# A change to a kernel

A Trainium2 kernel in Tile. Each change is traced through the code before it is run; then its result is given, and at the end why.

## The inputs

From the reference program:

~~~python
D_MODEL = 1024
BATCH = 1
SEQ = 128
DEPTH = 2
DEC_BATCH = 1
DEC_SEQ = 256
PAST_LEN = 128
GRID_W = 64
HEAD_DIM = 64
WIDTH_A = D_MODEL // 2
N_HEADS_A = WIDTH_A // HEAD_DIM
WIDTH_B = D_MODEL // 4
N_GROUPS_B = 4
GROUP_B = WIDTH_B // N_GROUPS_B
WIDTH_C = D_MODEL // 4
N_GROUPS_C = 4
GROUP_C = WIDTH_C // N_GROUPS_C
CHUNK = 128
MIX_WIDTH = WIDTH_A + WIDTH_B + WIDTH_C
PROJ_WIDTH = 3 * WIDTH_A + WIDTH_B + 2 * WIDTH_C
WIN_ROWS_MAX = 8
WIN_COLS = 16
D_FF = ((8 * D_MODEL // 3 + 127) // 128) * 128
N_SUB = 3
EPS = 1e-6
NEG = -1e30
kernel_name = 'hybrid_natten_fnet_gmlp_diffusion_step'
_first_inputs = setup_inputs
_narrow_inputs = setup_inputs
~~~

The reference program's inputs, by name, type and shape:

~~~text
x_prompt: float32 [1, 128, 1024]
x_sample: float32 [1, 256, 1024]
cache_k: float32 [1, 2, 128, 8, 64]
cache_v: float32 [1, 2, 128, 8, 64]
c: float32 [1, 1024]
c_ctx: float32 [1024]
ada_w: float32 [2, 1024, 9216]
ada_b: float32 [2, 9216]
norm_pre: float32 [2, 3, 1024]
norm_post: float32 [2, 3, 1024]
ffn_w_in: float32 [2, 2, 1024, 5632]
ffn_w_out: float32 [2, 2, 2816, 1024]
w_in: float32 [2, 1024, 2304]
w_out: float32 [2, 1024, 1024]
rpb: float32 [2, 8, 15, 31]
gmlp_norm: float32 [2, 4, 64]
gmlp_w: float32 [2, 4, 128, 128]
gmlp_b: float32 [2, 4, 128]
~~~

## The kernel

This version passes the check below.

~~~python
import numpy as np
import concourse.bass as bass
from concourse import mybir
F32 = mybir.dt.float32
F32R = mybir.dt.float32r
AF = mybir.ActivationFunctionType
ALU = mybir.AluOpType
AX = mybir.AxisListType
PSUM = bass.MemoryType.PSUM
P = 128
D = 1024
KT = D // P
LAYERS = 2
TP = 128
TS = 256
T = TP + TS
FF = 2816
FT = FF // P
HEADS = 8
HD = 64
EPS = 1e-6
BIG = 1e30
RANGES = ((0, 0, TP), (1, TP, T))
def fragment(ap, dims, offset=0):
    return bass.AP(tensor=ap.tensor, offset=ap.offset + offset, ap=dims)
HOLD = 5
ADA = 3
AHEAD = 3
GROUP = 4
BY_PE = (0, 1, 3, 5, 7)
def model(nc, tc, a, o):
    from contextlib import ExitStack
    ctx = ExitStack()
    pool = lambda name, bufs=1, **kw: ctx.enter_context(tc.tile_pool(name=name, bufs=bufs, **kw))
    cst = pool("cst")
    wp = pool("wp", 2)
    tp = pool("tp", 2)
    act = pool("act")
    pm = pool("pm", 6, space=PSUM)
    px = pool("px", 2, space=PSUM)
    ctx.enter_context(tc.manual_schedule())
    def load(name, shape, where=cst):
        t = where.tile(shape, F32, name="c_" + name)
        nc.sync.dma_start(out=t, in_=a[name])
        return t
    ones = cst.tile([P, P], F32, name="ones")
    nc.vector.memset(ones, 1.0)
    ccol = load("ccol", [P, KT, 2])
    nc.scalar.activation(ccol, ccol, AF.Silu)
    cb = cst.tile([P, 2, D], F32, name="cb")
    for j in range(2):
        nc.sync.dma_start(out=cb[:, j, :], in_=fragment(a["crow"], [[0, P], [1, D]], j * D))
        nc.scalar.activation(cb[:, j, :], cb[:, j, :], AF.Silu)
    adab = load("ada_b", [P, LAYERS, 9, KT])
    npre = load("norm_pre", [P, LAYERS * 3, KT])
    x = cst.tile([P, KT, T], F32, name="x")
    zero = cst.tile([P, P], F32, name="zero")
    nc.vector.memset(zero, 0.0)
    eps = cst.tile([P, 2], F32, name="eps")
    nc.vector.memset(eps[:, 0:1], EPS)
    nc.vector.memset(eps[:, 1:2], EPS * EPS)
    junk = cst.tile([P, D], F32, name="junk")
    warm = cst.tile([P, 1], F32, name="warm")
    mods = {(l, b): cst.tile([P, KT, 2], F32, name=f"mod{l}_{b}") for l in range(LAYERS) for b in range(9)}
    def ada_load(key, where=wp, **kw):
        l, b, f = key
        w = where.tile([P, D], F32, name="adaw", **(kw or dict(tag="ada", bufs=ADA)))
        nc.sync.dma_start(out=w, in_=a["ada_w"][l, b * KT + f])
        return key, w
    def ada_tail(key, w):
        l, b, f = key
        s = tp.tile([P, 1], F32, tag="s1", name="s1")
        nc.scalar.activation(w, w, AF.Copy, accum_out=s)
        nc.gpsimd.tensor_tensor(out=mods[l, b][:, f, 1:2], in0=s, in1=adab[:, l, b, f:f + 1], op=ALU.add)
    def ada_sum(key, w, share, ctxs=(0, 1)):
        l, b, f = key
        m = mods[l, b]
        for j in [0] if share else ctxs:
            nc.vector.tensor_tensor_reduce(
                out=junk, in0=w, in1=cb[:, j, :], scale=1.0, scalar=adab[:, l, b, f:f + 1],
                op0=ALU.mult, op1=ALU.add, accum_out=m[:, f, j:j + 1])
        if share:
            nc.gpsimd.tensor_tensor(out=w, in0=w, in1=cb[:, 1, :], op=ALU.mult)
    order = [(l, b, f) for l in range(LAYERS) for b in range(9) for f in range(KT)]
    order = [t for t in order if t[0] or t[1] > 1]
    coming, summing, owed, done = [], [], [0], set()
    def need(l, b):
        while (l, b) > (0, 1) and not all((l, b, f) in done for f in range(KT)):
            print("late", l, b)
            ada_some(1)
    def ada_more(n):
        for _ in range(n):
            if order:
                coming.append(ada_load(order.pop(0)))
    def ada_some(n):
        for t in summing:
            ada_tail(*t)
            done.add(t[0])
        owed[0] += n
        n = min(owed[0], 2, len(coming))
        owed[0] -= n
        begin, summing[:] = coming[:n], coming[:n]
        for t in begin:
            coming.remove(t)
            ada_sum(*t, True)
        ada_more(ADA - len(coming) - len(summing))
    def split(hi, lo, src, eng=None):
        nc.scalar.copy(hi, src)
        (eng or nc.vector).tensor_tensor(out=lo, in0=src, in1=hi, op=ALU.subtract)
    stream = []
    for l in range(LAYERS):
        for i in range(2):
            for m in range(FT):
                stream += [(a["ffn_w_in"][l, i, m], D), (a["ffn_w_in"][l, i, FT + m], D)]
            for m in range(KT):
                w = a["ffn_w_out"][l, i, m]
                stream += [(w[:, :1024], 1024), (w[:, 1024:2048], 1024), (w[:, 2048:], 768)]
            if i == 0:
                stream += [(a["w_in"][l, m], D) for m in range(18)] + [(a["w_out"][l, m], D) for m in range(KT)]
    raws, parts_of, at = [], [], [0]
    def load_to(n):
        for src, w in stream[len(raws):n]:
            raw = wp.tile([P, 1024], F32, tag="raw", bufs=AHEAD, name="raw")
            nc.sync.dma_start(out=raw[:, :w], in_=src)
            raws.append(raw)
    def split_to(n, eng=None):
        for i in range(len(parts_of), min(n, len(stream))):
            w = stream[i][1]
            hi = wp.tile([P, 1024], F32R, tag="whi", bufs=HOLD, name="whi")
            lo = wp.tile([P, 1024], F32R, tag="wlo", bufs=HOLD, name="wlo")
            split(hi[:, :w], lo[:, :w], raws[i][:, :w], eng)
            parts_of.append((hi, lo))
            load_to(i + 1 + AHEAD)
    def take(n=1):
        at[0] += n
        split_to(at[0] - n + HOLD)
        return parts_of[at[0] - n:at[0]]
    def mm3(ps, whi, wlo, hhi, hlo, start, stop):
        nc.tensor.matmul(ps, whi, hhi, start=start, stop=False)
        nc.tensor.matmul(ps, whi, hlo, start=False, stop=False)
        nc.tensor.matmul(ps, wlo, hhi, start=False, stop=stop)
    def bank(where=None):
        where = where or pm
        return where.tile([P, 512], F32, tag="mm" if where is pm else "px", name="ps")
    def products(ps, w, parts, ks, first=0, last=None, base=0):
        last = len(parts) - 1 if last is None else last
        whi, wlo = w
        for k in ks:
            s = slice((k - base) * P, (k - base + 1) * P)
            mm3(ps, whi[:, s], wlo[:, s], *parts[k], k == first, k == last)
    def bc(col, n):
        return col.unsqueeze(2).to_broadcast([P, col.shape[1], n])
    def sumsq(ps, sq, start, stop):
        nc.tensor.matmul(ps, ones, sq, start=start, stop=stop)
    def small(name):
        return tp.tile([P, T], F32, tag=name, bufs=1, name=name)
    class Enter:
        def __init__(self, l, s, post):
            self.l, self.s, self.post = l, s, post
            self.A = tp.tile([P, KT, 2], F32, tag="A", name="A")
        def gain(self, k):
            l, s = self.l, self.s
            need(l, 3 * s + 1)
            nc.vector.scalar_tensor_tensor(
                out=self.A[:, k, :], in0=mods[l, 3 * s + 1][:, k, :], scalar=1.0,
                in1=bc(npre[:, l * 3 + s, k], 2), op0=ALU.add, op1=ALU.mult)
        def columns_high(self, k):
            nc.scalar.copy(self.hhi[:, k, T:], mods[self.l, 3 * self.s][:, k, :])
        def columns_low(self, k):
            nc.vector.tensor_tensor(out=self.hlo[:, k, T:], in0=mods[self.l, 3 * self.s][:, k, :],
                                    in1=self.hhi[:, k, T:], op=ALU.subtract)
        def high(self, k):
            for j, b, e in RANGES:
                nc.scalar.activation(self.hhi[:, k, b:e], x[:, k, b:e], AF.Copy, scale=self.A[:, k, j:j + 1])
        def low(self, k):
            for j, b, e in RANGES:
                nc.vector.scalar_tensor_tensor(
                    out=self.hlo[:, k, b:e], in0=x[:, k, b:e], scalar=self.A[:, k, j:j + 1],
                    in1=self.hhi[:, k, b:e], op0=ALU.mult, op1=ALU.subtract)
        def square(self, k):
            if k == 0:
                self.acc = small("accx")
                nc.scalar.activation(self.acc, x[:, k, :], AF.Square)
            else:
                sq = tp.tile([P, T], F32, tag="sq", name="sqx")
                nc.scalar.activation(sq, x[:, k, :], AF.Square)
                nc.gpsimd.tensor_tensor(out=self.acc, in0=self.acc, in1=sq, op=ALU.add)
        def update(self, k, step=None):
            post = self.post
            if step != 1:
                nc.vector.tensor_tensor(out=x[:, k, :], in0=x[:, k, :], in1=post.sy, op=ALU.mult)
            if step != 0:
                nc.vector.tensor_tensor(out=x[:, k, :], in0=x[:, k, :], in1=post.yg[:, k, :], op=ALU.add)
        def factor(self):
            ps = bank(px)[:, :T]
            sumsq(ps, self.acc, True, True)
            r = self.r
            if self.post is None:
                nc.scalar.activation(r, ps, AF.Sqrt, scale=1.0 / D, bias=eps[:, 0:1])
            else:
                nc.vector.scalar_tensor_tensor(out=r, in0=ps, scalar=1.0 / D, in1=r, op0=ALU.mult, op1=ALU.add)
                nc.scalar.activation(r, r, AF.Sqrt)
            nc.vector.reciprocal(r, r)
        def group(self):
            post = self.post
            self.r = small("r")
            self.hhi = act.tile([P, KT, T + 2], F32R, tag="hhi", name="hhi")
            self.hlo = act.tile([P, KT, T + 2], F32R, tag="hlo", name="hlo")
            self.parts = [(self.hhi[:, k, :], self.hlo[:, k, :]) for k in range(KT)]
            if post is None:
                at[0] += GROUP
                ps = [bank() for _ in range(GROUP)]
                with tc.tile_pool(name="st", bufs=1) as sp:
                    tiles = []
                    for f in range(KT):
                        scale = ada_load((0, 1, f), sp, tag="scale", bufs=8)
                        if f in BY_PE:
                            shift = sp.tile([P, KT, P], F32, tag="shift", bufs=8, name="adas")
                            nc.sync.dma_start(out=shift, in_=a["ada_s"][BY_PE.index(f)])
                        else:
                            shift = ada_load((0, 0, f), sp, tag="shift", bufs=8)
                        tiles.append((scale, shift))
                        nc.sync.dma_start(out=x[:, f, :], in_=a["x"][:, f, :])
                        if f < AHEAD:
                            load_to(f + 1)
                    sums = {}
                    def shifts(f):
                        if f in BY_PE:
                            sums[f] = bank(px)[:, 0:2]
                            for k in range(KT):
                                nc.tensor.matmul(sums[f], tiles[f][1][:, k, :], ccol[:, k, :],
                                                 start=k == 0, stop=k == KT - 1)
                    def second(f):
                        fs = slice(f, f + 1)
                        self.low(f)
                        if f in BY_PE:
                            nc.vector.tensor_tensor(out=mods[0, 0][:, f, :], in0=sums[f],
                                                    in1=adab[:, 0, 0, fs].to_broadcast([P, 2]), op=ALU.add)
                        else:
                            ada_tail(*tiles[f][1])
                        self.columns_high(fs)
                        self.columns_low(fs)
                    def group(f):
                        for g in range(min(f + 1, GROUP)):
                            for k in (range(f + 1) if g == f else [f]):
                                products(ps[g][:, :T + 2], parts_of[g], self.parts, [k])
                    shifts(0)
                    shifts(1)
                    for f in range(KT):
                        fs = slice(f, f + 1)
                        self.square(f)
                        split_to(f + 1 if f < 5 else 5, nc.gpsimd)
                        ada_sum(*tiles[f][0], False, [0])
                        if f:
                            second(f - 1)
                        if f not in BY_PE:
                            ada_sum(*tiles[f][1], True)
                        ada_sum(*tiles[f][0], False, [1])
                        self.gain(fs)
                        self.high(f)
                        if f:
                            group(f - 1)
                        if f + 2 < KT:
                            shifts(f + 2)
                    second(KT - 1)
                    self.factor()
                    group(KT - 1)
                ada_more(ADA)
            else:
                w = parts_of[at[0]:at[0] + GROUP]
                at[0] += GROUP
                ps = [bank() for _ in range(GROUP)]
                self.columns_high(slice(0, KT))
                post.std()
                self.update(0)
                self.high(0)
                self.columns_low(slice(0, KT))
                for k in range(KT):
                    if k + 1 < KT:
                        self.update(k + 1, 0)
                    self.low(k)
                    if k + 1 < KT:
                        self.update(k + 1, 1)
                    self.square(k)
                    if k + 1 < KT:
                        self.high(k + 1)
                    if k == 1:
                        split_to(at[0] + 1, nc.gpsimd)
                    if k == 3:
                        nc.scalar.activation(self.r, post.ps, AF.Identity, scale=EPS / D, bias=eps[:, 1:2])
                    for g in range(GROUP):
                        products(ps[g][:, :T + 2], w[g], self.parts, [k])
                        if k == KT - 1:
                            if g == 1:
                                self.factor()
                            if g < 2:
                                split_to(at[0] + 2 + g)
            return ps
        def restore(self):
            post = self.post
            if post is not None:
                nc.vector.reciprocal(post.sy, post.sy)
                for k in range(KT):
                    nc.gpsimd.tensor_tensor(out=x[:, k, :], in0=x[:, k, :], in1=post.sy, op=ALU.mult)
        def biased(self, ps):
            t = tp.tile([P, T], F32, tag="t", bufs=3, name="t")
            b = tp.tile([P, 2], F32, tag="b", bufs=4, name="b")
            nc.vector.tensor_copy(b, ps[:, T:T + 2])
            nc.vector.tensor_tensor(out=t, in0=ps[:, :T], in1=self.r, op=ALU.mult)
            return t, b
    class Post:
        def __init__(self, l, s):
            need(l, 3 * s + 2)
            self.gg = tp.tile([P, KT, 2], F32, tag="gg", name="gg")
            nc.vector.scalar_tensor_tensor(
                out=self.gg, in0=mods[l, 3 * s + 2], scalar=(1.0 if s == 1 else 0.5),
                in1=bc(npost[:, l * 3 + s, :], 2), op0=ALU.mult, op1=ALU.mult)
            self.yg = act.tile([P, KT, T], F32, tag="yg", name="yg")
            self.acc = small("accy")
        def add(self, m, y):
            if m == 0:
                nc.scalar.activation(self.acc, y, AF.Square)
                nc.scalar.activation(warm, self.acc[:, 0:1], AF.Sqrt)
            else:
                sq = tp.tile([P, T], F32, tag="sq", name="sqy")
                nc.scalar.activation(sq, y, AF.Square)
                if m < KT - 1:
                    nc.gpsimd.tensor_tensor(out=self.acc, in0=self.acc, in1=sq, op=ALU.add)
                else:
                    sumsq(self.ps, sq, False, True)
            for j, b, e in RANGES:
                if m < KT - 1:
                    nc.scalar.activation(self.yg[:, m, b:e], y[:, b:e], AF.Copy, scale=self.gg[:, m, j:j + 1])
                else:
                    nc.vector.tensor_scalar_mul(self.yg[:, m, b:e], y[:, b:e], self.gg[:, m, j:j + 1])
        def most(self):
            self.ps = bank(px)[:, :T]
            sumsq(self.ps, self.acc, True, False)
        def std(self):
            self.sy = small("sy")
            nc.scalar.activation(self.sy, self.ps, AF.Sqrt, scale=1.0 / D, bias=eps[:, 0:1])
        def finish(self):
            self.std()
            r = self.sy
            nc.vector.reciprocal(r, r)
            for m in range(KT):
                t = tp.tile([P, T], F32, tag="t", bufs=3, name="t")
                eng = nc.gpsimd if m % 3 == 2 else nc.vector
                eng.tensor_tensor(out=t, in0=self.yg[:, m, :], in1=r, op=ALU.mult)
                eng.tensor_tensor(out=x[:, m, :], in0=x[:, m, :], in1=t, op=ALU.add)
                nc.sync.dma_start(out=o["y"][:, m, :], in_=x[:, m, :])
    def spread(n, i, of):
        return n * (i + 1) // of - n * i // of
    def ffn(l, s, post, ada_in, ada_out, enter, after):
        ps = enter.group()
        with tc.tile_pool(name="ff", bufs=1) as fp:
            ahi = fp.tile([P, FT, T], F32R, name="ahi")
            alo = fp.tile([P, FT, T], F32R, name="alo")
            def leave(m, pg, pu):
                t, bg = enter.biased(pg)
                for j, b, e in RANGES:
                    nc.scalar.activation(t[:, b:e], t[:, b:e], AF.Silu, bias=bg[:, j:j + 1])
                up, bu = enter.biased(pu)
                for j, b, e in RANGES:
                    nc.vector.scalar_tensor_tensor(
                        out=up[:, b:e], in0=up[:, b:e], scalar=bu[:, j:j + 1], in1=t[:, b:e],
                        op0=ALU.add, op1=ALU.mult)
                split(ahi[:, m, :], alo[:, m, :], up, nc.gpsimd)
            pairs = [(0, ps[0], ps[1]), (1, ps[2], ps[3])]
            leave(*pairs[0])
            split_to(at[0] + HOLD - 1)
            for m in range(2, FT):
                leave(*pairs[-1])
                for _ in range(2):
                    w, = take()
                    p = bank()
                    products(p[:, :T + 2], w, enter.parts, range(KT))
                    ps.append(p)
                pairs.append((m, ps[-2], ps[-1]))
                if m == 2:
                    enter.restore()
                ada_some(spread(ada_in, m - 2, FT - 2))
            leave(*pairs[-1])
            parts = [(ahi[:, k, :], alo[:, k, :]) for k in range(FT)]
            post = Post(l, s)
            last = None
            for m in range(KT):
                p = bank()[:, :T]
                for c, (b, e) in enumerate(((0, 8), (8, 16), (16, 22))):
                    w, = take()
                    if c == 1 and m == KT - 1:
                        post.most()
                    products(p, w, parts, range(b, e), base=b)
                    if c == 0 and last is not None:
                        post.add(m - 1, last)
                    if c < 2 and m < KT - 1:
                        ada_some(spread(ada_out, m * 2 + c, 2 * KT - 2))
                last = p
                if m == KT - 2:
                    after()
            post.add(KT - 1, last)
        return post
    def mix(l, post, enter, after):
        ps = enter.group()
        with tc.tile_pool(name="mx", bufs=1) as mp, tc.tile_pool(name="m2", bufs=2) as m2:
            qk = act.tile([P, 8, T], F32, tag="yg", name="qk")
            dft_c = load("dft_c", [P, 2 * P], mp)
            cmask = load("cmask", [P, 2, 64], mp)
            ck = mp.tile([P, 4, P], F32, name="ck")
            nc.sync.dma_start(out=ck, in_=a["cache_k"][l])
            cv = mp.tile([P, 512], F32, name="cv")
            nc.sync.dma_start(out=cv, in_=a["cache_v"][l])
            gw = mp.tile([P, 4, P], F32, name="gw")
            nc.sync.dma_start(out=gw, in_=a["gmlp_w"][l])
            gb = mp.tile([P, 2, P], F32, name="gb")
            for g in range(4):
                nc.sync.dma_start(
                    out=gb[64 * (g % 2):64 * (g % 2) + 64, g // 2, :],
                    in_=fragment(a["gmlp_b"], [[0, 64], [1, P]], (l * 4 + g) * P))
            dft_s = load("dft_s", [P, 2, 2 * TS], mp)
            dft_p = load("dft_p", [P, 2 * TP], mp)
            ut = mp.tile([P, 2, T], F32, name="ut")
            v = mp.tile([P, 3, 512], F32, name="v")
            gv = mp.tile([P, 3, 256], F32, name="gv")
            f1 = mp.tile([P, 3, 2, 2 * P], F32, name="f1")
            ahi = mp.tile([P, 4, T], F32R, name="ahi")
            alo = mp.tile([P, 4, T], F32R, name="alo")
            def bias_of(h):
                raw = m2.tile([P, 6, 64], F32, tag="rpb", name="rpb")
                for half in range(2):
                    nc.sync.dma_start(
                        out=raw[64 * half:64 * half + 64],
                        in_=fragment(a["rpb"], [[1, 64], [31, 6], [1, 64]],
                                     (l * HEADS + h) * 465 + (5 - half) * 31 - 48))
                bias = m2.tile([P, 6, 64], F32, tag="bias", name="bias")
                nc.gpsimd.tensor_tensor(
                    out=bias, in0=raw[:, :, ::-1],
                    in1=cmask[:, 0:1, :].to_broadcast([P, 6, 64]), op=ALU.mult)
                nc.gpsimd.tensor_tensor(
                    out=bias, in0=bias,
                    in1=cmask[:, 1:2, :].to_broadcast([P, 6, 64]), op=ALU.add)
                return bias
            def project():
                w, = take()
                p = bank()
                products(p[:, :T + 2], w, enter.parts, range(KT))
                return p
            def leave(p, out, func):
                t, b = enter.biased(p)
                out = t if out is None else out
                for j, c, e in RANGES:
                    nc.scalar.activation(out[:, c:e], t[:, c:e], func, bias=b[:, j:j + 1])
                return out
            def turn(t):
                ps = bank(px)[:, :T].rearrange("p (t c) -> p t c", t=3)
                for i in range(3):
                    nc.tensor.transpose(ps[:, i, :], t[:, i * P:i * P + P], ident)
                return ps
            GELU, SAME = AF.Gelu_apprx_tanh, AF.Identity
            def channels(c, t):
                for i in range(3):
                    p = bank(px)[:, :2 * P]
                    nc.tensor.matmul(p, t[:, i * P:i * P + P], dft_c, start=True, stop=True)
                    (nc.scalar.copy if i % 2 else nc.vector.tensor_copy)(f1[:, i, c, :], p)
            def normalise():
                g3 = gv.rearrange("p t (g c) -> p (t g) c", g=4)
                mu = m2.tile([P, 12], F32, tag="mu", name="mu")
                var = m2.tile([P, 12], F32, tag="var", name="var")
                nc.vector.tensor_reduce(out=mu, in_=g3, axis=AX.X, op=ALU.add)
                nc.vector.tensor_scalar_mul(mu, mu, 1.0 / HD)
                nc.vector.tensor_tensor(out=g3, in0=g3, in1=bc(mu, HD), op=ALU.subtract)
                gsq = m2.tile([P, 12, HD], F32, tag="pt", name="gsq")
                nc.gpsimd.tensor_tensor(out=gsq, in0=g3, in1=g3, op=ALU.mult)
                nc.vector.tensor_reduce(out=var, in_=gsq, axis=AX.X, op=ALU.add)
                nc.scalar.activation(var, var, AF.Sqrt, scale=1.0 / HD, bias=eps[:, 0:1])
                nc.vector.reciprocal(var, var)
                nc.vector.tensor_tensor(out=g3, in0=g3, in1=bc(var, HD), op=ALU.mult)
            pf0 = project()
            g0 = leave(ps[0], None, GELU)
            g1 = leave(ps[1], None, GELU)
            pf1 = project()
            leave(ps[2], ut[:, 0, :], GELU)
            leave(ps[3], ut[:, 1, :], GELU)
            pk = project()
            nc.scalar.copy(gv[:, :, 0:P], turn(g0))
            nc.scalar.copy(gv[:, :, P:], turn(g1))
            t0 = leave(pf0, None, SAME)
            pq = project()
            channels(0, t0)
            t1 = leave(pf1, None, SAME)
            leave(pk, qk[:, 4, :], SAME)
            normalise()
            bias = [bias_of(0), bias_of(1)]
            pv = project()
            channels(1, t1)
            leave(pq, qk[:, 0, :], SAME)
            enter.restore()
            class Pair:
                def __init__(self, hp):
                    self.hp, self.units, self.pt = hp, {}, {}
                def scores(self, e, t):
                    hp = self.hp
                    rows = slice(64 * e, 64 * e + 64)
                    q = qk[rows, hp, TP + P * t:TP + P * t + P]
                    ps = bank()
                    nc.tensor.matmul(ps[:, :TS], q, qk[rows, 4 + hp, TP:], start=True, stop=True)
                    nc.tensor.matmul(ps[:, TS:T], q, ck[rows, hp, :], start=True, stop=True)
                    if t == 0:
                        nc.tensor.matmul(ps[:, T:], qk[rows, hp, :TP], qk[rows, 4 + hp, :TP], start=True, stop=True)
                    self.units[e, t] = ps
                def softmax(self, e):
                    bias = self.bias[e]
                    ts = []
                    for t in range(2):
                        ps = self.units[e, t]
                        p = m2.tile([P, 512], F32, tag="p", bufs=3, name="p")
                        st = m2.tile([P, 8], F32, tag="st", bufs=3, name="st")
                        ts.append((p, st))
                        nc.vector.tensor_tensor_reduce(
                            out=p[:, :TS], in0=ps[:, :TS], in1=bias[:, 2 - 2 * t:6 - 2 * t, :], scale=-0.125,
                            scalar=3e38, op0=ALU.add, op1=ALU.min, accum_out=st[:, 0:1])
                        nc.vector.tensor_tensor_reduce(
                            out=p[:, TS:T], in0=ps[:, TS:T], in1=zero, scale=-0.125,
                            scalar=st[:, 0:1], op0=ALU.add, op1=ALU.min, accum_out=st[:, 1:2])
                        nc.scalar.activation(p[:, :T], p[:, :T], AF.Exp, scale=-1.0, bias=st[:, 1:2],
                                             accum_out=st[:, 3:4])
                        if t == 0:
                            nc.vector.tensor_tensor_reduce(
                                out=p[:, T:], in0=ps[:, T:], in1=zero, scale=-0.125,
                                scalar=3e38, op0=ALU.add, op1=ALU.min, accum_out=st[:, 2:3])
                            nc.scalar.activation(p[:, T:], p[:, T:], AF.Exp, scale=-1.0, bias=st[:, 2:3],
                                                 accum_out=st[:, 4:5])
                    for t, (p, st) in enumerate(ts):
                        nc.vector.reciprocal(st[:, 5:7 - t], st[:, 3:5 - t])
                        nc.vector.tensor_scalar_mul(p[:, :T], p[:, :T], st[:, 5:6])
                        if t == 0:
                            nc.vector.tensor_scalar_mul(p[:, T:], p[:, T:], st[:, 6:7])
                        self.units[e, t] = p
                def flip(self, e, t):
                    p = self.units[e, t]
                    n = 512 - t * P
                    ptp = bank(px)[:, :n]
                    for c in range(n // P):
                        cs = slice(c * P, c * P + P)
                        nc.tensor.transpose(ptp[:, cs], p[:, cs], ident)
                    if t == 0:
                        self.pt[e] = m2.tile([P, 7, P], F32, tag="pt", name="pt")
                    pt = self.pt[e]
                    nc.scalar.copy(pt[:, t:6:2, :], ptp[:, :T].rearrange("p (c q) -> p c q", c=3))
                    if t == 0:
                        nc.scalar.copy(pt[:, 6, :], ptp[:, T:])
                def values(self, e):
                    if e == 0:
                        self.oacc = bank()[:, :T]
                    rows = slice(64 * e, 64 * e + 64)
                    h = 2 * self.hp + e
                    vs = slice(64 * h, 64 * h + 64)
                    pt, oacc = self.pt[e], self.oacc
                    for c in range(3):
                        vv = v[:, 1 + c, vs] if c < 2 else cv[:, vs]
                        nc.tensor.matmul(oacc[rows, TP:], vv, pt[:, 2 * c:2 * c + 2, :], start=c == 0, stop=c == 2)
                    nc.tensor.matmul(oacc[rows, :TP], v[:, 0, vs], pt[:, 6, :], start=True, stop=True)
                    if e == 1:
                        split(ahi[:, self.hp, :], alo[:, self.hp, :], oacc)
            def tokens(c):
                ps = bank()
                for i in range(4):
                    t, n = i // 2, i % 2
                    nc.tensor.matmul(ps[:, TP:T], f1[:, 1 + t, c, n * P:n * P + P], dft_s[:, t, n * TS:n * TS + TS],
                                     start=i == 0, stop=i == 3)
                for n in range(2):
                    nc.tensor.matmul(ps[:, :TP], f1[:, 0, c, n * P:n * P + P], dft_p[:, n * TP:n * TP + TP],
                                     start=n == 0, stop=n == 1)
                split(ohi[:, c, :], olo[:, c, :], ps[:, :T])
            def gate(c):
                ps = bank()[:, :T]
                for t in range(3):
                    for e in range(2):
                        g = 2 * c + e
                        nc.tensor.matmul(ps[64 * e:64 * e + 64, t * P:t * P + P], gv[:, t, 64 * g:64 * g + 64],
                                         gw[:, g, :], start=True, stop=True)
                sp = m2.tile([P, T], F32, tag="sp", bufs=1, name="sp")
                nc.vector.scalar_tensor_tensor(
                    out=sp.rearrange("p (t q) -> p t q", t=3), in0=ps.rearrange("p (t q) -> p t q", t=3),
                    scalar=gn[:, l, c:c + 1], in1=gb[:, c:c + 1, :].to_broadcast([P, 3, P]),
                    op0=ALU.mult, op1=ALU.add)
                nc.vector.tensor_tensor(out=sp, in0=sp, in1=ut[:, c, :], op=ALU.mult)
                split(ohi[:, 2 + c, :], olo[:, 2 + c, :], sp)
            pair = None
            post = None
            outs = []
            for hp in range(4):
                more = hp < 3
                before, pair = pair, Pair(hp)
                pair.bias = bias
                if before is not None:
                    before.values(1)
                pair.scores(0, 0)
                pair.scores(0, 1)
                tv = leave(pv, None, SAME)
                pair.softmax(0)
                if more:
                    pk = project()
                else:
                    nc.sync.dma_start(out=o["nk"][l], in_=qk[:, 4:8, 0:TP])
                    ohi = act.tile([P, 4, T], F32R, tag="hhi", name="ohi")
                    olo = act.tile([P, 4, T], F32R, tag="hlo", name="olo")
                    halves = [(h[:, k, :], g[:, k, :]) for h, g in ((ohi, olo), (ahi, alo)) for k in range(4)]
                    tokens(0)
                    gate(0)
                    tokens(1)
                    gate(1)
                nc.scalar.copy(v[:, :, hp * P:hp * P + P], turn(tv))
                pair.flip(0, 0)
                pair.scores(1, 0)
                pair.scores(1, 1)
                pair.flip(0, 1)
                pair.softmax(1)
                if more:
                    leave(pk, qk[:, 5 + hp, :], SAME)
                    bias = [bias_of(2 * hp + 2), bias_of(2 * hp + 3)]
                    pq = project()
                else:
                    w3 = take(3)
                    p = bank()[:, :T]
                    products(p, w3[0], halves, range(7))
                    outs.append(p)
                pair.values(0)
                pair.flip(1, 0)
                pair.flip(1, 1)
                if more:
                    leave(pq, qk[:, 1 + hp, :], SAME)
                    pv = project()
                else:
                    p = bank()[:, :T]
                    products(p, w3[1], halves, range(7))
                    outs.append(p)
            nc.sync.dma_start(out=o["nv"][l], in_=v[:, 0, :])
            pair.values(1)
            post = Post(l, 1)
            p = bank()[:, :T]
            products(p, w3[2], halves, range(7))
            outs.append(p)
            for i, p in enumerate(outs):
                products(p, w3[i], halves, [7])
            for m in range(3, KT):
                w, = take()
                p = bank()[:, :T]
                products(p, w, halves, range(2))
                for i in range(3) if m == 3 else [m - 1]:
                    post.add(i, outs[i])
                products(p, w, halves, range(2, 5))
                if m == KT - 1:
                    post.most()
                products(p, w, halves, range(5, KT))
                outs.append(p)
                if m == KT - 2:
                    after()
            post.add(KT - 1, outs[KT - 1])
        return post
    plan = {(0, 0): (30, 20), (0, 2): (24, 16), (1, 0): (22, 12), (1, 2): (8, 0)}
    cur, post = Enter(0, 0, None), None
    load_to(1)
    npost = load("norm_post", [P, LAYERS * 3, KT])
    ident = load("ident", [P, P])
    gn = load("gmlp_norm", [P, LAYERS, 2])
    for l in range(LAYERS):
        for s in range(3):
            coming_in = []
            def after():
                if l < LAYERS - 1 or s < 2:
                    e = Enter(*((l, s + 1) if s < 2 else (l + 1, 0)), None)
                    e.gain(slice(0, KT))
                    coming_in.append(e)
            cur.post = post
            post = mix(l, post, cur, after) if s == 1 else ffn(l, s, post, *plan[l, s], cur, after)
            cur = coming_in[0] if coming_in else None
    post.finish()
    ctx.close()
def host(inputs):
    z = {}
    f = lambda n: np.asarray(inputs[n])
    tiles = lambda w: w.reshape(*w.shape[:-2], w.shape[-2] // P, P, w.shape[-1] // P, P)
    xs = np.concatenate([f("x_prompt")[0], f("x_sample")[0]], 0)
    z["x"] = xs.T.reshape(KT, P, T).transpose(1, 0, 2)
    c2 = np.stack([f("c_ctx"), f("c")[0]])
    z["crow"] = c2.reshape(1, 2 * D)
    z["ccol"] = c2.reshape(2, KT, P).transpose(2, 1, 0)
    z["ada_s"] = f("ada_w")[0, :, :D].reshape(KT, P, KT, P).transpose(2, 1, 0, 3)[[0, 1, 3, 5, 7]]
    z["ada_w"] = f("ada_w").transpose(0, 2, 1).reshape(LAYERS, 9 * KT, P, D)
    z["ada_b"] = f("ada_b").reshape(LAYERS, 9, KT, P).transpose(3, 0, 1, 2)
    z["norm_pre"] = f("norm_pre").reshape(LAYERS * 3, KT, P).transpose(2, 0, 1)
    z["norm_post"] = f("norm_post").reshape(LAYERS * 3, KT, P).transpose(2, 0, 1)
    w = tiles(f("ffn_w_in"))
    z["ffn_w_in"] = w.transpose(0, 1, 4, 3, 2, 5).reshape(LAYERS, 2, 2 * FT, P, D)
    w = tiles(f("ffn_w_out"))
    z["ffn_w_out"] = w.transpose(0, 1, 4, 3, 2, 5).reshape(LAYERS, 2, KT, P, FF)
    order = [16, 17, 14, 15, 12, 13] + [b + h for h in range(4) for b in (4, 0, 8)]
    z["w_in"] = tiles(f("w_in")).transpose(0, 3, 2, 1, 4)[:, order].reshape(LAYERS, 18, P, D)
    w = f("w_out")
    z["w_out"] = tiles(np.concatenate([w[:, 512:], w[:, :512]], 1)).transpose(0, 3, 2, 1, 4).reshape(LAYERS, KT, P, D)
    z["cache_k"] = f("cache_k")[0].reshape(LAYERS, P, 4, P).transpose(0, 3, 2, 1)
    z["cache_v"] = f("cache_v")[0].reshape(LAYERS, P, 512)
    z["rpb"] = f("rpb")[..., ::-1]
    z["gmlp_norm"] = f("gmlp_norm").reshape(LAYERS, 2, P).transpose(2, 0, 1)
    z["gmlp_w"] = f("gmlp_w").transpose(0, 3, 1, 2)
    z["gmlp_b"] = f("gmlp_b")
    z["ident"] = np.eye(P)
    def dft(n):
        k = np.outer(np.arange(n), np.arange(n)) % n
        t = 2 * np.pi * k / n
        return np.cos(t), np.sin(t)
    c, s = dft(TS)
    z["dft_s"] = (np.concatenate([c, -s], 1) / np.sqrt(TS * HD)).reshape(2, P, 2 * TS).transpose(1, 0, 2)
    c, s = dft(TP)
    z["dft_p"] = np.concatenate([c, -s], 1) / np.sqrt(TP * HD)
    c, s = dft(HD)
    z["dft_c"] = np.concatenate([np.kron(np.eye(2), c), np.kron(np.eye(2), s)], 1)
    j = np.arange(64)
    st = np.clip(j - 8, 0, 48)
    m = (j[None] >= st[:, None]) & (j[None] < st[:, None] + 16)
    m = np.concatenate([m, m], 0).astype(np.float32)
    z["cmask"] = np.stack([m * 8, (m - 1) * BIG], 1)
    return {k: np.ascontiguousarray(v, dtype=np.float32) for k, v in z.items()}
OUTS = {"y": (P, KT, T), "nk": (LAYERS, P, 4, P), "nv": (LAYERS, P, 512)}
def kernel(**inputs):
    import concourse.bacc as bacc
    import concourse.tile as tile
    from concourse.bass_utils import run_bass_kernel_spmd
    nc = bacc.Bacc("TRN2", target_bir_lowering=False, num_devices=1)
    z = host(inputs)
    a = {k: nc.dram_tensor(f"in_{k}_dram", v.shape, F32, kind="ExternalInput").ap() for k, v in z.items()}
    o = {k: nc.dram_tensor(f"out_{i}_dram", s, F32, kind="ExternalOutput").ap()
         for i, (k, s) in enumerate(OUTS.items())}
    with tile.TileContext(nc) as tc:
        model(nc, tc, a, o)
    r = run_bass_kernel_spmd(nc, [{f"in_{k}_dram": v for k, v in z.items()}], core_ids=[0]).results[0]
    y, nk, nv = (r[f"out_{i}_dram"] for i in range(3))
    y = np.ascontiguousarray(y.transpose(2, 1, 0).reshape(T, D))
    nk = np.ascontiguousarray(nk.transpose(0, 3, 2, 1).reshape(1, LAYERS, TP, HEADS, HD))
    nv = np.ascontiguousarray(nv.reshape(1, LAYERS, TP, HEADS, HD))
    return y[None, :TP], y[None, TP:], nk, nv
~~~

## The check

Each version is built for the chip and then run in the instruction-level simulator with its race detector on. The run must end, and the outputs must be finite and agree with the reference within bounds. A version can fail by a data race, a semaphore race, a deadlock, NaN or inf, wrong values, a read of memory that it has not written, or a refusal by the build. The simulator fills memory that was never written with NaN and refuses most reads of bytes that still belong to an earlier tile. Tile gives a tile its slot at its first write; tiles of one tag take their slots in the order in which the code first writes them, while other ready work may be reordered; a deadlock over slots is found when the kernel is built.

## Change 1, to the kernel above

~~~diff
--- before.py
+++ after.py
@@ -152,11 +152,14 @@
         return col.unsqueeze(2).to_broadcast([P, col.shape[1], n])
     def sumsq(ps, sq, start, stop):
         nc.tensor.matmul(ps, ones, sq, start=start, stop=stop)
+    def parts_tiles():
+        return [act.tile([P, KT, T + 2], F32R, tag=n, name=n) for n in ("hhi", "hlo")]
     def small(name):
         return tp.tile([P, T], F32, tag=name, bufs=1, name=name)
     class Enter:
         def __init__(self, l, s, post):
             self.l, self.s, self.post = l, s, post
+            self.acc = None
             self.A = tp.tile([P, KT, 2], F32, tag="A", name="A")
         def gain(self, k):
             l, s = self.l, self.s
@@ -178,13 +181,28 @@
                     out=self.hlo[:, k, b:e], in0=x[:, k, b:e], scalar=self.A[:, k, j:j + 1],
                     in1=self.hhi[:, k, b:e], op0=ALU.mult, op1=ALU.subtract)
         def square(self, k):
-            if k == 0:
+            if self.acc is None:
                 self.acc = small("accx")
                 nc.scalar.activation(self.acc, x[:, k, :], AF.Square)
             else:
                 sq = tp.tile([P, T], F32, tag="sq", name="sqx")
                 nc.scalar.activation(sq, x[:, k, :], AF.Square)
                 nc.gpsimd.tensor_tensor(out=self.acc, in0=self.acc, in1=sq, op=ALU.add)
+        def begin(self, post, parts):
+            self.post = post
+            self.x0 = small("accx")
+            y0 = post.yg[:, 0, :]
+            self.hhi, self.hlo = parts or parts_tiles()
+            hi, lo = self.y0 = self.hhi[:, KT - 1, :], self.hlo[:, KT - 1, :]
+            shift = mods[self.l, 3 * self.s][:, 0, :]
+            for j, b, e in RANGES:
+                A = self.A[:, 0, j:j + 1]
+                nc.scalar.activation(self.x0[:, b:e], x[:, 0, b:e], AF.Copy, scale=A)
+                nc.scalar.activation(hi[:, b:e], y0[:, b:e], AF.Copy, scale=A)
+                nc.vector.scalar_tensor_tensor(out=lo[:, b:e], in0=y0[:, b:e], scalar=A, in1=hi[:, b:e],
+                                               op0=ALU.mult, op1=ALU.subtract)
+            nc.scalar.copy(hi[:, T:], shift)
+            nc.vector.tensor_tensor(out=lo[:, T:], in0=shift, in1=hi[:, T:], op=ALU.subtract)
         def update(self, k, step=None):
             post = self.post
             if step != 1:
@@ -204,8 +222,8 @@
         def group(self):
             post = self.post
             self.r = small("r")
-            self.hhi = act.tile([P, KT, T + 2], F32R, tag="hhi", name="hhi")
-            self.hlo = act.tile([P, KT, T + 2], F32R, tag="hlo", name="hlo")
+            if post is None:
+                self.hhi, self.hlo = parts_tiles()
             self.parts = [(self.hhi[:, k, :], self.hlo[:, k, :]) for k in range(KT)]
             if post is None:
                 at[0] += GROUP
@@ -270,28 +288,53 @@
                 w = parts_of[at[0]:at[0] + GROUP]
                 at[0] += GROUP
                 ps = [bank() for _ in range(GROUP)]
-                self.columns_high(slice(0, KT))
+                for g in range(GROUP):
+                    if g == 2:
+                        post.all()
+                    mm3(ps[g][:, :T + 2], w[g][0][:, :P], w[g][1][:, :P], *self.y0, True, False)
                 post.std()
-                self.update(0)
-                self.high(0)
-                self.columns_low(slice(0, KT))
+                t0 = tp.tile([P, T], F32, tag="sq", name="t0")
+                nc.vector.tensor_tensor(out=self.hhi[:, 0, :T], in0=self.x0, in1=post.sy, op=ALU.mult)
+                nc.gpsimd.tensor_tensor(out=t0, in0=self.x0, in1=post.sy, op=ALU.mult)
+                self.columns_high(slice(1, KT - 1))
+                self.update(1)
+                self.high(1)
+                nc.vector.tensor_tensor(out=self.hlo[:, 0, :T], in0=t0, in1=self.hhi[:, 0, :T], op=ALU.subtract)
+                self.columns_low(slice(1, KT - 1))
                 for k in range(KT):
-                    if k + 1 < KT:
+                    if 0 < k < KT - 1:
                         self.update(k + 1, 0)
-                    self.low(k)
-                    if k + 1 < KT:
+                    if k:
+                        self.low(k)
+                    if 0 < k < KT - 1:
                         self.update(k + 1, 1)
-                    self.square(k)
-                    if k + 1 < KT:
+                    if k:
+                        self.square(k)
+                    if 0 < k < KT - 1:
                         self.high(k + 1)
                     if k == 1:
                         split_to(at[0] + 1, nc.gpsimd)
+                    if k == 2:
+                        self.update(0)
+                        self.square(0)
                     if k == 3:
+                        self.columns_high(slice(KT - 1, KT))
+                        self.columns_low(slice(KT - 1, KT))
                         nc.scalar.activation(self.r, post.ps, AF.Identity, scale=EPS / D, bias=eps[:, 1:2])
+                    n = T + 2 if k else T
+                    hhi, hlo = self.hhi[:, k, :n], self.hlo[:, k, :n]
+                    ks = slice(k * P, k * P + P)
+                    if k < 2:
+                        for g in range(GROUP):
+                            nc.tensor.matmul(ps[g][:, :n], w[g][0][:, ks], hhi, start=False, stop=False)
+                            nc.tensor.matmul(ps[g][:, :n], w[g][1][:, ks], hhi, start=False, stop=False)
+                        for g in range(GROUP):
+                            nc.tensor.matmul(ps[g][:, :n], w[g][0][:, ks], hlo, start=False, stop=False)
+                        continue
                     for g in range(GROUP):
-                        products(ps[g][:, :T + 2], w[g], self.parts, [k])
+                        mm3(ps[g][:, :n], w[g][0][:, ks], w[g][1][:, ks], hhi, hlo, False, k == KT - 1)
                         if k == KT - 1:
-                            if g == 1:
+                            if g == 0:
                                 self.factor()
                             if g < 2:
                                 split_to(at[0] + 2 + g)
@@ -327,7 +370,7 @@
                 if m < KT - 1:
                     nc.gpsimd.tensor_tensor(out=self.acc, in0=self.acc, in1=sq, op=ALU.add)
                 else:
-                    sumsq(self.ps, sq, False, True)
+                    self.sq = sq
             for j, b, e in RANGES:
                 if m < KT - 1:
                     nc.scalar.activation(self.yg[:, m, b:e], y[:, b:e], AF.Copy, scale=self.gg[:, m, j:j + 1])
@@ -336,10 +379,13 @@
         def most(self):
             self.ps = bank(px)[:, :T]
             sumsq(self.ps, self.acc, True, False)
+        def all(self):
+            sumsq(self.ps, self.sq, False, True)
         def std(self):
             self.sy = small("sy")
             nc.scalar.activation(self.sy, self.ps, AF.Sqrt, scale=1.0 / D, bias=eps[:, 0:1])
         def finish(self):
+            self.all()
             self.std()
             r = self.sy
             nc.vector.reciprocal(r, r)
@@ -397,7 +443,7 @@
                         ada_some(spread(ada_out, m * 2 + c, 2 * KT - 2))
                 last = p
                 if m == KT - 2:
-                    after()
+                    after(post)
             post.add(KT - 1, last)
         return post
     def mix(l, post, enter, after):
@@ -603,8 +649,8 @@
                     pk = project()
                 else:
                     nc.sync.dma_start(out=o["nk"][l], in_=qk[:, 4:8, 0:TP])
-                    ohi = act.tile([P, 4, T], F32R, tag="hhi", name="ohi")
-                    olo = act.tile([P, 4, T], F32R, tag="hlo", name="olo")
+                    following = parts_tiles()
+                    ohi, olo = [h[:, 0:4, :T] for h in following]
                     halves = [(h[:, k, :], g[:, k, :]) for h, g in ((ohi, olo), (ahi, alo)) for k in range(4)]
                     tokens(0)
                     gate(0)
@@ -655,7 +701,7 @@
                 products(p, w, halves, range(5, KT))
                 outs.append(p)
                 if m == KT - 2:
-                    after()
+                    after(post, following)
             post.add(KT - 1, outs[KT - 1])
         return post
     plan = {(0, 0): (30, 20), (0, 2): (24, 16), (1, 0): (22, 12), (1, 2): (8, 0)}
@@ -667,12 +713,12 @@
     for l in range(LAYERS):
         for s in range(3):
             coming_in = []
-            def after():
+            def after(post, parts=None):
                 if l < LAYERS - 1 or s < 2:
                     e = Enter(*((l, s + 1) if s < 2 else (l + 1, 0)), None)
                     e.gain(slice(0, KT))
+                    e.begin(post, parts)
                     coming_in.append(e)
-            cur.post = post
             post = mix(l, post, cur, after) if s == 1 else ffn(l, s, post, *plan[l, s], cur, after)
             cur = coming_in[0] if coming_in else None
     post.finish()
~~~

### Trace

1. Diff in order.
 - `parts_tiles` makes tiles of tags `hhi` and `hlo` (pool `act`, one slot each, [128, 8, 386] F32R).
 - `Enter.acc` starts as None, and `square` tests that instead of `k == 0`.
 - `begin` is new: `x0` (tag `accx`), chunk 7 of `hhi`/`hlo`, and reads of `mods`, `x`, `post.yg`.
 - `group` allocates the parts only when `post is None`.
 - The else branch is rebuilt: early matmuls on `y0`, chunk 0 handled apart, a `t0` of tag `sq`, and changed column slices and loop conditions.
 - `Post.add` keeps its last `sq`; `all` issues the matmul, and `finish` calls it.
 - `after` takes a post and parts.
 - In `mix`, `ohi`/`olo` become slices of `following`.

2. Does `x0` collide with `accx`? Tag `accx` has one slot. The old Enter's `acc` is last read in its `factor`, long before `begin` at `m == KT - 2`. The next `accx` tile is first written in `square(1)`, since k = 0 does not call `square`. Before it in program order come the two readers of `x0`: the Vector multiply into `hhi[:, 0, :T]` and the GpSimd multiply into `t0`. Both wait only for `post.sy` and `x0`, so no cycle forms and the slot passes on in order.

3. Are the sources of `begin` ready? In `ffn`, `post.add(0)` runs in trip m = 1 and `after(post)` in trip m = 6, so `yg[:, 0, :]` is written. In `mix`, `add(0..2)` runs at m = 3, and `after` at m = 6. `mods[l, 3s]` precedes `mods[l, 3s+1]` in `order`, and `gain` has already called `need` for the latter. `x[:, 0, :]` has been through `restore` by then. Every source is written earlier.

4. Does `begin` overwrite live parts? In `ffn` the old `enter.parts` are last read by the products of m = 21, before the output loop. In `mix` the last `project` is in trip hp = 2, and `following` is created in hp = 3. There `ohi` is chunks 0..3, columns 0..383, while `begin` writes chunk 7. These are disjoint, and the tag change has its release behind it.

5. `sq` has two slots. The last `sqy` is held until `post.all()`, after the matmuls of g = 0 and 1. `t0` takes the other slot, whose earlier `sqy` was read by GpSimd's add. `square(2)` then takes the slot of the stored `sq`, read by `all`. The order of first writes agrees with the order of readers; no deadlock arises here.

6. PSUM of the first four groups. `mm3(ps[g][:, :T + 2], ..., *self.y0, True, False)` starts each bank over 386 columns with chunk 0's weight. Later matmuls use `start=False`, with `k == KT - 1` giving the stop. For k = 0, n = 384, so columns 384..385 keep the weight times the shift from `y0`. Over T the sum is W0·(yg0·A) + W0·(x0·sy), the wanted chunk 0. The Trainium skill's PSUM page says a matmul without `first_mm` adds where the bit is set, and the opening one set it. `post.all()` writes another bank, opened in `most`. The first four outputs come out right.

7. Chunk 7 is reused: `columns_high(slice(KT - 1, KT))` at k = 3 and `high(7)` at k = 6 overwrite `y0`, after its matmuls in program order. Tile tracks that write after read.

8. `factor` at g = 0 follows `square(7)`, and all eight squares are in `acc` (1 creates it; 2, 0, 3..7 add). `update(0)` at k = 2 runs once, and `update(1)` before the loop once; k = 1..6 update 2..7. `split_to(at[0] + 2)` still follows the last read of `w[0]`. This closes.

9. What do the later products read? `self.parts = [(self.hhi[:, k, :], self.hlo[:, k, :]) for k in range(KT)]` covers all 386 columns of every chunk, chunk 0 among them. The question is who writes chunk 0, columns 384..385, under the new tile. Listing the writers of `hhi`:
 - `begin`: chunk 7 only, all columns.
 - Vector multiply: `self.hhi[:, 0, :T]`, columns 0..383.
 - `columns_high(slice(1, KT - 1))`: chunks 1..6, columns 384..385.
 - `columns_high(slice(KT - 1, KT))`: chunk 7.
 - `high(1)` before the loop, then `high(k + 1)` for k = 1..6: chunks 2..7, columns below 384.
 
 The `hlo` list is the same, with `low(k)` for k = 1..7. Among the removed lines were `columns_high(slice(0, KT))`, `high(0)` and `columns_low(slice(0, KT))`. Nothing now writes `hhi[:, 0, 384:386]` or `hlo[:, 0, 384:386]` when `post` is set. In `mix`, `following` adds only chunks 0..3 up to column T, so those two columns stay unwritten there also.

10. The first reader: `mix` at l = 0, s = 1. `group` returns, and `pf0 = project()` runs `products(p[:, :T + 2], w, enter.parts, range(KT))`. For k = 0 the moving operand is `hhi[:, 0, 0:386]`, which includes the two unwritten columns. The bytes belong to the slot that the first Enter's `hhi` filled, in the same tag with one slot, so they hold an earlier tile's data. The check refuses such a read. The path has no branch that avoids it.

11. A second fault lies in the same chunk: columns 0..383 hold only x0·sy. The `y0` share entered the first four groups by separate matmuls, and chunk 7 no longer holds it. From `project` on, the yg0·A share and shift of chunk 0 are missing, so later outputs would be wrong values. That shows only if the run got past step 10.

12. Weighing: slots, banks and stop flags close in steps 2 to 8. The unwritten columns of chunk 0 are read on every schedule, at the first `project` of layer 0's mix, before any output is compared. The missing `y0` share ranks second. The forecast is a refused read of bytes that still hold an earlier tile's data.

Verdict before the run: it reads memory that it has not written, or goes out of bounds (chance of passing: 3 in 100).

### Result

The version read memory that it had not written, or went out of bounds.

~~~text
RuntimeError: Attempt to read data for sbuf tensor hhi_3017 (id: 477) accessed memory that's potentially conflicting with
  - hhi_125 (line 156, 
~~~

## Trying a fix

Step 10 found it: the message refuses a read of hhi_3017 over bytes of hhi_125, both from line 156; the rest is cut. Chunk 0 needs its two shift columns and, by step 11, its full product in both halves, rewritten after the partial products and update(0).

~~~diff
--- before.py
+++ after.py
@@ -318,4 +318,8 @@
                         self.update(0)
                         self.square(0)
+                        self.high(0)
+                        self.low(0)
+                        self.columns_high(slice(0, 1))
+                        self.columns_low(slice(0, 1))
                     if k == 3:
                         self.columns_high(slice(KT - 1, KT))
~~~

At k == 2 x[:, 0, :] holds x*sy + yg, so chunk 0 of hhi and hlo becomes complete over 386 columns before any later product. The first four groups read the partial chunk at k == 0, earlier in program order, so the overwrite waits for those matmuls and no cycle forms. No tile or slot is added. The remaining risk is a value or slot fault that the refused read hid. Chance of passing: 90 in 100.

The patched version passed the check.

The run confirms the patch, which was not run on a chip: the refused read is gone and the outputs agree. It cures the fault, since later products get chunk 0's shift columns and its full value in both halves. It gives up no part of the change, only adding six writes at `k == 2`.

## Why change 1 failed

The rule comes from the check's text: most reads of bytes that still belong to an earlier tile are refused. In the kernel before the change, `columns_high(slice(0, KT))` and `columns_low(slice(0, KT))` protected the later read. The second rule is one of values: an operand that later products share must hold the whole value, and before the change `high(0)` and the loop's `low(0)` wrote it from the updated x. By the code a chip would be harmed too, since `project` would multiply stale shift columns into the biases; that was not run.

The trace in hindsight. The forecast was right. Step 9, listing every writer of chunk 0 against the 386 columns in `self.parts`, decided it, and step 10 named the likely first reader. Step 2 says too much in one place: it has both readers of `x0` wait only for `post.sy` and `x0`. The GpSimd multiply also waits for the `sq` slot of `t0`, which step 5 treats, and after a `mix` the Vector multiply also waits for the matmuls that read chunk 0 of `ohi`. Both waits are on earlier instructions, so step 2's conclusion stands. Step 11's second fault never showed in the failing run because the read stopped first; the patched version does not have it, since `high(0)` and `low(0)` follow `update(0)`. The closures in steps 2 to 8 concern lines that the patch leaves standing, and the patched version passed in the simulator.

To carry over. When a change writes one chunk of a shared operand by a special path, list the writers of each of its column ranges, the extra columns at the end included, and compare them with the widest later reader. Check also that later readers that need the full value do not get the partial one that suffices for the first groups.
